# Sequence model block with SSD, pooling, product-key experts, GLA and S5

A Trainium2 kernel in raw Bass, and a series of changes to it. Each change is traced through the code, then its result is given.

Five engine programs run in one block and share a large SBUF arena, `A`, whose regions are reused from stage to stage. The sync engine streams weight tiles into a ring, Tensor multiplies into PSUM banks, Scalar and Vector evacuate and transform, and GpSimd loads constants, reloads `ADA` slots, builds one-hot matrices and rearranges S5 data with DMAs. All cross-engine order comes from named semaphores, several of which share one hardware semaphore at an offset given by `S.base`. On Scalar and Vector, `Turn.do` attaches an increment to each instruction given to it and waits for it at once, counting through `base` outside a loop and through `i`, `per` and `k` inside `tn.loop`.

## The inputs

The reference program's inputs, by name, type and shape:

~~~text
x: float32 [1, 512, 1024]
c: float32 [1, 1024]
w_ada: float32 [1, 1024, 6144]
b_ada: float32 [1, 6144]
norm_mix: float32 [1, 1024]
norm_ffn: float32 [1, 1024]
w_in: float32 [1, 1024, 3088]
pool_w: float32 [1, 4, 128, 128]
pool_b: float32 [1, 4, 128]
pool_scale: float32 [1, 4, 128]
conv_w: float32 [1, 4, 1536]
conv_b: float32 [1, 1536]
dt_bias: float32 [1, 16]
a_log: float32 [1, 16]
d_skip: float32 [1, 16]
ssd_norm: float32 [1, 1024]
w_out: float32 [1, 1536, 1024]
w_query: float32 [1, 1024, 2048]
sub_keys1: float32 [1, 8, 128, 128]
sub_keys2: float32 [1, 8, 128, 128]
expert_down: float32 [1, 16384, 1024]
expert_up: float32 [1, 16384, 1024]
norm_final: float32 [1024]
meta_tokens_2: float32 [16, 1024]
g_mix_pre_2: float32 [1, 1024]
w_in_2: float32 [1, 1024, 6160]
w_gate_up_2: float32 [1, 16, 512]
b_gate_2: float32 [1, 512]
gla_norm_g_2: float32 [1, 4, 256]
w_o_gla_2: float32 [1, 1024, 1024]
a_re_2: float32 [1, 64, 64]
a_im_2: float32 [1, 64, 64]
log_step_2: float32 [1, 64]
b_re_2: float32 [1, 64, 64, 16]
b_im_2: float32 [1, 64, 64, 16]
c_re_2: float32 [1, 64, 16, 64]
c_im_2: float32 [1, 64, 16, 64]
d_skip_2: float32 [1, 1024]
w_glu_2: float32 [1, 1024, 2048]
b_glu_2: float32 [1, 2048]
w_out_2: float32 [1, 1024, 1024]
g_mix_post_2: float32 [1, 1024]
g_ffn_pre_2: float32 [1, 1024]
w_ff1_2: float32 [1, 1024, 4096]
w_ff2_2: float32 [1, 4096, 1024]
g_ffn_post_2: float32 [1, 1024]
~~~

## The kernel

This version passes the check below. Parts that the changes do not touch are left out, as marked.

~~~python
import numpy as np
from contextlib import ExitStack, contextmanager
import concourse.bass as bass
from concourse import mybir
F32 = mybir.dt.float32
U32 = mybir.dt.uint32
ALU = mybir.AluOpType
ACT = mybir.ActivationFunctionType
AX = mybir.AxisListType
P = 128
D, T = 1024, 512
KT = D // P
EPS = 1e-6
POOL_G = 4
HEADS, HD = 16, 64
CH = 128
NCH = T // CH
PH, TOPK, NKEY = 8, 16, 128
SLOTS = PH * TOPK
META = 16
T2 = T + META
GH, DV = 4, 256
GC = 64
GCH = [(0, META)] + [(META + GC * c, GC) for c in range(T // GC)]
S5G, S5H, S5N = 64, 16, 64
SB = 8
NB = T2 // SB
GP = P // S5H
ER = 4
EROUNDS = NKEY // ER
CONST = {}
# ... lines 32 to 37 left out
NCONST = _at
PAR = {}
# ... lines 40 to 45 left out
NPAR = _at
TWO_PI = 2.0 * np.pi
MAGIC = 12582912.0
C1 = 6.28125
C2 = float(np.float32(TWO_PI - 6.28125))
PI_IN = 3.1415925
STAGES = {
# ... lines 53 to 56 left out
NSLOT, SLOT = 4, 2048
SHARED = {
# ... lines 59 to 75 left out
    "dve_events": [("pads", 1), ("h_ready", 8), ("conv_acc", 12), ("pooled", 4), ("dt_x", 1), ("acs", 1), ("aend_x", 1),
# ... lines 77 to 79 left out
                   ("mixed", 1), ("h_mid", 8), ("hn_ready", 8), ("ff1_out", 1), ("h_end", 8), ("fin", 1)],
    "dve_1": [("dte_x", 3), ("seg", 16), ("sc_free", 4), ("ktok", 9), ("s5_WT", 8)],
    "dve_2": [("xdte", 3), ("mdec", 16), ("gate_x", 4), ("sm", 9), ("s5_ang", 8)],
    "dve_3": [("yoff", 6), ("sel", 4), ("st", 32), ("s5_V9", 8)],
    "dve_4": [("ytok", 8), ("b_hot", 128), ("s5_w", 8)],
    "dve_5": [("yt_ready", 8), ("e_w", 128), ("s5_H", 8)],
}
PLACE = {}
# ... lines 88 to 93 left out
class Sems:
    def __init__(self, nc, ctx):
        self.nc, self.ctx, self.made = nc, ctx, {}
    def __getitem__(self, name):
        name = PLACE.get(name, (name, 0))[0]
        if name not in self.made:
            self.made[name] = self.ctx.enter_context(self.nc.semaphore(name))
        return self.made[name]
    def base(self, name):
        return PLACE.get(name, (name, 0))[1]
class Turn:
    def __init__(self, eng, sems, own):
        self.eng, self.sems, self.own = eng, sems, own
        self.base, self.k, self.per, self.i = {}, {}, {}, None
    def do(self, ins, sem=None):
        sem = sem or self.own
        ins.then_inc(self.sems[sem], 1)
        if self.i is None:
            self.base[sem] = self.base.get(sem, 0) + 1
            self.eng.wait_ge(self.sems[sem], self.sems.base(sem) + self.base[sem])
        else:
            self.k[sem] = self.k.get(sem, 0) + 1
            self.eng.wait_ge(self.sems[sem], self.i * self.per[sem] + (self.sems.base(sem) + self.base.get(sem, 0) + self.k[sem]))
    def wait(self, sem, value):
        self.eng.wait_ge(self.sems[sem], self.sems.base(sem) + value)
    @contextmanager
    def loop(self, n, **per):
        with self.eng.Fori(0, n) as i:
            self.i, self.per, self.k = i, per, {}
            yield i
            assert self.k == per, (self.k, per)
        self.i = None
        for sem, m in per.items():
            self.base[sem] = self.base.get(sem, 0) + m * n
def build(nc, io):
    ctx = ExitStack()
    with ctx:
        def sb(name, shape, dt=F32):
            return ctx.enter_context(nc.sbuf_tensor(name, shape, dt))
        S = Sems(nc, ctx)
        ARENA = 49408
        A = sb("arena", [P, ARENA])
        PS = ctx.enter_context(nc.psum_tensor("psum", [P, 4096], F32))
        cst = sb("cst", [P, NCONST])
        par = sb("par", [P, NPAR])
        mod = sb("mod", [P, 48])
        gsc = sb("gsc", [P, 16])
        RS = sb("rs", [P, T2])
        w16 = sb("w16", [P, 256])
        small = sb("small", [P, 336])
        tick = sb("tick", [P, 8])
        RING = 0
        X = NSLOT * SLOT
        XW = KT * T2
        H = X + XW
        R0 = H + XW
        def reg(off, n, parts=P):
            return A[0:parts, off:off + n]
        def con(name, parts=P):
            a, w = CONST[name]
            return cst[0:parts, a:a + w]
        def pr(name, j=None):
            a, w = PAR[name]
            return par[:, a:a + w] if j is None else par[:, a + j:a + j + 1]
        def bank(b, w=512, parts=P):
            return PS[0:parts, b * 512:b * 512 + w]
        def pair(b, parts=P):
            return PS[0:parts, b * 1024:(b + 1) * 1024].rearrange("p (h x) -> p h x", h=2)[:, :, 0:T2 // 2]
        def halves(ap):
            return ap.rearrange("p (h x) -> p h x", h=2)
        def bc(ap, shape):
            return ap.broadcast_to(shape)
# ... lines 166 to 168 left out
        XRAW = R0
        XRW = 4 + T
        CONV = XRAW + 12 * XRW
        Z = CONV + 12 * T
        YMIX = Z + 8 * T
        POOLU = YMIX + 12 * T
        PUW = 16 + T
        PTMP = POOLU + 4 * PUW
        SEL = PTMP + 2 * PUW
        XDTE = SEL + 2048
        CBM = XDTE + 3072
        assert CBM + 1024 <= ARENA
        XDT = XRAW
        MB_ = XRAW + 4096
        PWT = CBM + 1024
        assert PWT + 512 <= ARENA
        YTOK = POOLU
        HST = H
        BTOK = H + 3072
        ADA = POOLU
        CACT = YMIX
        DTB = YMIX + 4 * T
        QT = R0
        KEYS = QT + 16 * T
        SC = KEYS + 2048
        CAND = SC + 2048
        OH = CAND + 2048
        OH2 = OH + 2048
        PV = OH2 + 2048
        PUI = PV + 256
        PIF = PUI + 256
        TV = PIF + 256
        TU = TV + 128
        TF = TU + 3 * 128
        SELX = TF + 2 * 128
        GSTG = R0
        I1T, I2T, GT = X, X + T, X + 2 * T
        AB = X + 3 * T
        ABB = AB + 1024
        YACC = R0
        GRING = YACC + 8 * T
        ACTB = GRING + ER * T
        PROJ = R0
        PQ, PK, PVV, PU, PZG, PZS = (PROJ + T2 * n for n in (0, 4, 8, 16, 24, 32))
        TMP = PROJ + 40 * T2
        LA, DD, EE, QIN, KIN = (TMP + 4 * T2 * n for n in range(5))
        DEC = TMP + 20 * T2
        assert DEC + 36 <= ARENA
        KTOK, VTOK, ST, SM = DD, DD + 512, DD + 1536, LA
        RR = QIN
        UALL, YALL = PROJ, PROJ + 8 * T2
# ... lines 220 to 223 left out
        RSX = COS
        assert S2 + 528 <= ARENA
        XN = H
# ... lines 227 to 229 left out
        BBP = S5A + 192 + 640
        LR, LI, LMG = BBP + 128, BBP + 128 + 576, RSX
        T5 = LI + 576
        assert T5 + 576 <= XN + XW
        FF = R0
        MO = R0 + 32 * T2
# ... lines 236 to 242 left out
        def wslot(s, kt, mcols=P):
            return reg(RING + s * SLOT, kt * mcols).rearrange("p (k m) -> p k m", k=kt)
# ... lines 245 to 254 left out
        UNITS = u
        def load_stage(sp, name):
            nt, kt, parts, w = STAGES[name]
            src = io["w_" + name]
            n = kt * P
            first = name == "in"
            if first:
                for s in range(NSLOT):
                    sp.dma_start(reg(RING + s * SLOT, n), src[s]).then_inc(S[f"w_in{s}"], 16)
            with sp.Fori(1 if first else 0, nt * parts // NSLOT) as i:
                for s in range(NSLOT):
                    sp.wait_ge(S["unit_done"], S.base("unit_done") + i * NSLOT + (units[name] + s - 3))
                    sp.dma_start(reg(RING + s * SLOT, n), src[bass.ds(i * NSLOT + s, 1)].rearrange("o p n -> (o p) n"))\
                      .then_inc(S[f"w_in{s}"], 16)
        def stage_products(pe, name, rhs):
            nt, kt, parts, w = STAGES[name]
            cols = [(0, w)] if w <= 512 else [(0, w // 2), (w // 2, w // 2)]
            with pe.Fori(0, nt // 4) as i:
                for j in range(4):
                    for p in range(parts):
# ... lines 275 to 285 left out
        def evacuate(tn, name, first, n, op):
            parts = STAGES[name][2]
            with tn.loop(n // 4, bank_free=4) as i:
                for j in range(4):
                    tn.wait("unit_done", i * (4 * parts) + (units[name] + parts * (first + j + 1)))
                    op(j, i)
        def ev(tn, name, first):
            tn.base["bank_free"] = 4 + tiles[name] + first
        block = ctx.enter_context(nc.Block())
        @block.sync
        def _(sp):
            load_stage(sp, "in")
            load_stage(sp, "out")
            load_stage(sp, "query")
            def tile(src, i, r):
                return src[r] if i is None else src[bass.ds(i * ER + r, 1)].rearrange("o p n -> (o p) n")
            def load_down(i):
                for r in range(ER):
                    if i is not None:
                        sp.wait_ge(S["e_u"], S.base("e_u") + i * ER + (r - 3))
                    sp.dma_start(reg(RING + r * 1024, 1024), tile(io["down"], i, r)).then_inc(S[f"down_in{r}"], 16)
            def load_gates(i):
                for r in range(ER):
                    if i is not None:
                        sp.wait_ge(S["e_w"], S.base("e_w") + i * ER + (r - 3))
                    sp.dma_start(reg(GRING + r * T, T), tile(io["gates"], i, r)).then_inc(S[f"g_in{r}"], 16)
            def load_up(i):
                for r in range(ER):
                    sp.dma_start(reg(RING + 4096 + r * 1024, 1024), tile(io["up"], i, r)).then_inc(S[f"up_in{r}"], 16)
            sp.wait_ge(S["unit_done"], S.base("unit_done") + units["query"] + 16)
            load_down(None)
            load_up(None)
            for tb in range(4):
                sp.wait_ge(S["g_evac"], S.base("g_evac") + 2 + 32 * (tb + 1))
                sp.dma_start(io["gates"][:, :, tb * P:(tb + 1) * P].rearrange("j i t -> i j t"),
                             reg(GSTG + (tb % 2) * 16384, 16384).rearrange("p (j t) -> p j t", j=P))\
                  .then_inc(S[f"g_stored{tb % 2}"], 16)
            sp.wait_ge(S["g_stored0"], S.base("g_stored0") + 32)
            sp.wait_ge(S["g_stored1"], S.base("g_stored1") + 32)
            load_gates(None)
            with sp.Fori(1, EROUNDS) as i:
                load_down(i)
                load_gates(i)
                sp.wait_ge(S["e_y"], S.base("e_y") + i * 8)
                load_up(i)
            sp.wait_ge(S["e_y"], S.base("e_y") + EROUNDS * 8)
            for name in ("in2", "r2", "ogla", "glu", "out2", "ff1", "ff2"):
                load_stage(sp, name)
        @block.gpsimd
        def _(pool):
            pool.dma_start(cst[:, :], io["consts"]).then_inc(S["small_in"], 16)
            pool.dma_start(par[:, :], io["params"]).then_inc(S["small_in"], 16)
            pool.dma_start(reg(CACT, D), io["c"].broadcast_to([P, D])).then_inc(S["c_in"], 16)
            pool.dma_start(w16[:, :], io["w16"]).then_inc(S["small_in"], 16)
            pool.dma_start(reg(X, KT * T).rearrange("p (k t) -> p k t", k=KT), io["xT"].rearrange("(k p) t -> p k t", p=P))\
                .then_inc(S["x_in"], 16)
            for m in range(8):
                pool.dma_start(reg(ADA + m * 1024, 1024), io["w_ada"][m]).then_inc(S[f"ada_in{m}"], 16)
            with pool.Fori(1, 6) as i:
                for m in range(8):
                    pool.wait_ge(S["mod_done"], S.base("mod_done") + i * 8 + (m - 7))
                    pool.dma_start(reg(ADA + m * 1024, 1024), io["w_ada"][bass.ds(i * 8 + m, 1)]
                                   .rearrange("o p n -> (o p) n")).then_inc(S[f"ada_in{m}"], 16)
            pool.wait_ge(S["mod_done"], S.base("mod_done") + 48)
            pool.dma_start(reg(SEL, 2048, 16), io["sel"]).then_inc(S["sel_in"], 16)
            pool.dma_start(small[0:16, 320:322], io["dtal"]).then_inc(S["sel_in"], 16)
            pool.dma_start(reg(PWT, 512).rearrange("p (g d) -> p g d", g=4), io["pool_w"].rearrange("g c d -> c g d"))\
                .then_inc(S["poolw_in"], 16)
            pool.wait_ge(S["h2_ready"], S.base("h2_ready") + 8)
            pool.dma_start(reg(KEYS, 2048), io["keys"]).then_inc(S["keys_in"], 16)
            pool.dma_start(io["spill"], reg(X, KT * T)).then_inc(S["spilled"], 16)
            A_ = [reg(AB + u_ * 512, 512).rearrange("p (t i) -> p t i", t=4) for u_ in range(2)]
            pool.wait_ge(S["slots_T"], S.base("slots_T") + 8)
            with pool.Fori(0, 64) as i:
                for u_ in range(2):
                    pool.wait_ge(S["g_mm"], S.base("g_mm") + i * 2 + (u_ + 1))
                    nc.gpsimd.tensor_tensor(
                        A_[u_], bc(con("iota").unsqueeze(1), [P, 4, P]),
                        bc(A[:, bass.ds(i * 8 + (I1T + 4 * u_), 4)].unsqueeze(2), [P, 4, P]), ALU.subtract)\
                        .then_inc(S["a_diff"], 1)
                    pool.wait_ge(S["a_diff"], S.base("a_diff") + i * 2 + (u_ + 1))
                    nc.gpsimd.tensor_scalar(A_[u_], A_[u_], 0.0, None, ALU.is_equal).then_inc(S["a_hot"], 1)
            pool.wait_ge(S["g_mm"], S.base("g_mm") + 2 + 128)
            pool.wait_ge(S["spilled"], S.base("spilled") + 16)
            pool.dma_start(reg(X, KT * T), io["spill"]).then_inc(S["unspilled"], 16)
            pool.wait_ge(S["xf_ready"], S.base("xf_ready") + 8)
            pool.dma_start(A[:, X:X + XW].rearrange("p (k t) -> p k t", k=KT)[:, :, 0:META],
                           io["metaT"].rearrange("(k p) t -> p k t", p=P)).then_inc(S["meta_in"], 16)
            pool.dma_start(reg(DEC + 40, 512, 16), io["w_gate_up"]).then_inc(S["gate_in"], 16)
            pool.wait_ge(S["gla_done"], S.base("gla_done") + 1)
            pool.dma_start(io["u_d"].rearrange("t p x -> p t x"),
                           reg(PU, 8 * T2).rearrange("p (t x) -> p t x", t=8)).then_inc(S["u_out"], 16)
            pool.wait_ge(S["u_out"], S.base("u_out") + 16)
            ud = io["u_d"].rearrange("t (m h) (s c) -> s h (t m) c", h=S5H, s=SB)
            for s in range(SB):
                q = SB - 1 - s
                pool.dma_start(A[q * S5H:(q + 1) * S5H, UALL:UALL + S5G * NB].rearrange("p (g c) -> p g c", g=S5G),
                               ud[s]).then_inc(S["uall_in"], 16)
            pool.wait_ge(S["ogla_out"], S.base("ogla_out") + 1)
            pool.dma_start(reg(S5P, 4096), io["s5bc"]).then_inc(S["s5p_in"], 16)
            pool.dma_start(reg(S5A, 192), io["s5a"]).then_inc(S["s5p_in"], 16)
            with pool.Fori(0, 8) as i:
                pool.wait_ge(S["s5_K"], S.base("s5_K") + i * 2 + 2)
                for s in range(SB):
                    q = SB - 1 - s
                    pool.dma_start(
                        A[q * S5H:(q + 1) * S5H, TT_:TT_ + 1024].rearrange("p (g m) -> p g m", g=GP)[:, :, s * S5H:P],
                        A[0:S5H, KALL:KALL + 1024].rearrange("p (g m) -> p g m", g=GP)[:, :, 0:P - s * S5H])\
                        .then_inc(S["T_in"], 16)
            pool.wait_ge(S["s5_y"], S.base("s5_y") + 8)
            yd = io["y_d"].rearrange("t (m h) (s c) -> s h (t m) c", h=S5H, s=SB)
            for s in range(SB):
                pool.dma_start(yd[s], A[s * S5H:(s + 1) * S5H, YALL:YALL + S5G * NB]
                               .rearrange("p (g c) -> p g c", g=S5G)).then_inc(S["y_out"], 16)
            pool.wait_ge(S["y_out"], S.base("y_out") + 16 * SB)
            pool.dma_start(reg(Y8, 8 * T2).rearrange("p (t x) -> p t x", t=8),
                           io["y_d"].rearrange("t p x -> p t x")).then_inc(S["y8_in"], 16)
            pool.wait_ge(S["fin"], S.base("fin") + 1)
            pool.dma_start(io["out"].rearrange("(k p) t -> p k t", p=P),
                           A[:, X:X + XW].rearrange("p (k t) -> p k t", k=KT)[:, :, META:T2]).then_inc(S["stored"], 16)
            pool.wait_ge(S["stored"], S.base("stored") + 16)
        @block.scalar
        def _(act):
            tn = Turn(act, S, "act_own")
            do, wait = tn.do, tn.wait
            sc = nc.scalar
            def act_(out, in_, f, sem=None, **kw):
                do(sc.activation(out, in_, f, **kw), sem)
            def norm_root(out, src_bank, sem, scale=1.0 / D):
                act_(out, src_bank, ACT.Sqrt, sem, scale=scale, bias=EPS)
            wait("small_in", 48)
            wait("c_in", 16)
            act_(reg(CACT, D), reg(CACT, D), ACT.Silu, "cact")
            wait("x_in", 16)
            act_(reg(H, KT * T), reg(X, KT * T), ACT.Square, "sq1")
            wait("ss1", 1)
            norm_root(RS[:, 0:T], bank(7), "rt1")
            wait("h_ready", 8)
            wait("pads", 1)
            wait("dt_mm", 1)
            act_(A[0:16, DTB:DTB + T], bank(7, 512, 16), ACT.Copy, "dt_raw")
            ev(tn, "in", 0)
            evacuate(tn, "in", 0, 12, lambda j, i: act_(
                A[:, bass.ds(i * (4 * XRW) + (XRAW + j * XRW + 4), T)], bank(2 * j), ACT.Copy, "bank_free"))
            evacuate(tn, "in", 12, 8, lambda j, i: act_(
                A[:, bass.ds(i * (4 * T) + (Z + j * T), T)], bank(2 * j), ACT.Silu, "bank_free"))
            for m in range(12):
                wait("conv_acc", m + 1)
                act_(reg(CONV + m * T, T), reg(CONV + m * T, T), ACT.Silu, "conv_out", bias=pr("conv_b", m))
            wait("mod_done", 48)
            evacuate(tn, "in", 20, 4, lambda j, i: act_(
                A[:, bass.ds(i * 0 + (POOLU + j * PUW + 16), T)], bank(2 * j), ACT.Copy, "bank_free"))
# ... lines 438 to 464 left out
            evacuate(tn, "query", 0, 16, lambda j, i: act_(
                A[:, bass.ds(i * (4 * T) + (QT + j * T), T)], bank(2 * j), ACT.Copy, "bank_free"))
            with tn.loop(4, act_own=1, sc_set=4, gate_e=1, slots_T=2) as i:
                wait("sc_mm", i + 1)
                wait("sc_free", i)
                for b in range(4):
                    act_(reg(SC + b * 512, 512), bank(b), ACT.Copy, "sc_set")
                wait("gate_x", i + 1)
                act_(reg(SELX + 256, 128), reg(SELX + 256, 128), ACT.Exp, "gate_e")
                wait("slots_mm", i + 1)
# ... lines 475 to 479 left out
            for tb in range(4):
                if tb >= 2:
                    wait(f"g_stored{tb % 2}", 16)
                with tn.loop(16, g_evac=2) as i:
                    for u_ in range(2):
                        wait("g_mm", i * 2 + (2 + tb * 32 + u_ + 1))
                        stg = reg(GSTG + (tb % 2) * 16384, 16384).rearrange("p (j t) -> p t j", j=P)
                        act_(stg[:, bass.ds(i * 8 + 4 * u_, 4), :],
                             bank(u_).rearrange("p (t j) -> p t j", t=4), ACT.Copy, "g_evac")
            wait("g_stored0", 32)
            wait("g_stored1", 32)
            with tn.loop(EROUNDS, e_g=ER) as i:
                wait("e_y", i * 8)
                for r in range(ER):
# ... lines 494 to 523 left out
            def ev_u(j, i):
                dst = A[:, bass.ds(i * (4 * T2) + (PU + j * T2), T2)].rearrange("p (s c) -> p c s", s=SB)
                for h in range(2):
                    src = bank(2 * j + h, T2 // 2).rearrange("p (c s) -> p c s", s=SB)
                    act_(dst[:, h * NB // 2:(h + 1) * NB // 2, :], src, ACT.Copy, "bank_free" if h else None)
            with tn.loop(2, bank_free=4, act_own=4) as i:
                for j in range(4):
                    wait("unit_done", i * 4 + (units["in2"] + 16 + j + 1))
# ... lines 532 to 557 left out
            act_(reg(LI, 576), reg(LI, 576), ACT.Sin, "s5_e")
            with tn.loop(8, s5_cs=2, s5_W=2, s5_K=2, s5_S=1, s5_y=1) as i:
                wait("s5_ang", i + 1)
                act_(reg(SIN, 528), reg(ANG, 528), ACT.Sin, "s5_cs")
# ... lines 562 to 605 left out
        def _(pe):
            mm = nc.tensor.matmul
            def w_(sem, v):
                pe.wait_ge(S[sem], S.base(sem) + v)
            def tok(off, w=T):
                return lambda k, c0, cw: A[:, off + k * w + c0:off + k * w + c0 + cw]
            def sumsq(src, n, w, out, sem, start=True):
                cols = [(0, w)] if w <= 512 else [(0, w // 2), (w // 2, w // 2)]
                for h, (c0, cw) in enumerate(cols):
                    for k in range(n):
                        last = mm(bank(out + h, cw), ones, reg(src + k * w + c0, cw), start=(k == 0), stop=(k == n - 1))
                last.then_inc(S[sem], 1)
            def drained(name):
                w_("bank_free", 4 + tiles[name] + STAGES[name][0])
            def T_(out, in_, n):
                return nc.tensor.transpose(out, in_, cst[0:n, 0:n])
            w_("small_in", 48)
            def ssd_diag(h):
                w_("mdec", h + 1)
                w_("xdt", 8)
                for c in range(NCH):
                    last = mm(bank(2 + c)[:, (h % 8) * HD:(h % 8 + 1) * HD], reg(MB_ + (h % 2) * T + c * CH, CH),
                              reg(XDT + c * 1024 + h * HD, HD), start=True, stop=True)
                last.then_inc(S["diag_mm"], 1)
# ... lines 630 to 641 left out
            w_("aend_x", 1)
            mm(bank(6)[:, 128:192], cst[0:16, CONST["ones"][0]:CONST["ones"][0] + P], small[0:16, 0:64], start=True,
               stop=True).then_inc(S["acol_mm"], 1)
            w_("conv_out", 12)
# ... lines 646 to 709 left out
            def scores(tb):
                w_("sc_set", 4 * tb)
                for hh in range(16):
                    last = mm(bank(hh // 4)[:, (hh % 4) * P:(hh % 4 + 1) * P], reg(QT + hh * T + tb * P, P),
                              reg(KEYS + hh * P, P), start=True, stop=True)
                last.then_inc(S["sc_mm"], 1)
            scores(0)
            for tb in range(4):
                if tb < 3:
                    scores(tb + 1)
                w_("sel", tb + 1)
                w_("slots_T", 2 * tb)
                for n in range(3):
                    last = T_(bank(4)[:, n * P:(n + 1) * P], reg(SELX + n * P, P), P)
                last.then_inc(S["slots_mm"], 1)
            w_("slots_T", 8)
            with pe.Fori(0, 64) as i:
                for u_ in range(2):
                    pe.wait_ge(S["a_hot"], S.base("a_hot") + i * 2 + (u_ + 1))
                    pe.wait_ge(S["b_hot"], S.base("b_hot") + i * 2 + (u_ + 1))
                    pe.wait_ge(S["g_evac"], S.base("g_evac") + i * 2 + (u_ + 1))
                    for t in range(4):
                        last = mm(bank(u_)[:, t * P:(t + 1) * P], reg(AB + u_ * 512 + t * P, P),
                                  reg(ABB + u_ * 512 + t * P, P), start=True, stop=True)
                    last.then_inc(S["g_mm"], 1)
            w_("g_evac", 130)
            with pe.Fori(0, EROUNDS) as i:
                for r in range(ER):
                    w_(f"down_in{r}", i * 16 + 16)
# ... lines 739 to 812 left out
            swap = con("swap")
            with pe.Fori(0, 8) as i:
                pe.wait_ge(S["s5_WT"], S.base("s5_WT") + i + 1)
                for g in range(GP):
# ... lines 817 to 859 left out
        def _(dve):
            tn = Turn(dve, S, "dve_own")
            do, wait = tn.do, tn.wait
            v = nc.vector
            def tt(out, a, b, op, sem=None):
                do(v.tensor_tensor(out, a, b, op), sem)
            def ts(out, a, s1, s2, op0, op1=None, sem=None):
                do(v.tensor_scalar(out, a, s1, s2, op0, op1) if op1 is not None else
                   v.tensor_scalar(out, a, s1, s2, op0), sem)
            def stt(out, a, s, b, op0, op1, sem=None):
                do(v.scalar_tensor_tensor(out, a, s, b, op0, op1), sem)
            def three(off, a, b=None):
                return reg(off, a * b).rearrange("p (a b) -> p a b", a=a)
            v.memset(tick[:, 0:1], 0.0).then_inc(S["bank_free"], 4)
            v.memset(tick[:, 1:2], 0.0).then_inc(S["g_mm"], 2)
            v.memset(tick[:, 2:3], 0.0).then_inc(S["g_evac"], 2)
            v.memset(tick[:, 3:4], 0.0).then_inc(S["e_acc"], 4)
            tn.base["e_acc"] = 4
            for m in range(12):
                do(v.memset(reg(XRAW + m * XRW, 4), 0.0), "pads" if m == 11 else None)
            wait("small_in", 48)
            wait("cact", 1)
            def mod_row(n):
                wait(f"ada_in{n % 8}", 16 * (n // 8 + 1))
                do(v.tensor_tensor_reduce(out=reg(CACT + 1024, D), in0=reg(ADA + (n % 8) * 1024, D), in1=reg(CACT, D),
                                          scale=1.0, scalar=0.0, op0=ALU.mult, op1=ALU.add,
                                          accum_out=mod[:, n:n + 1]), "mod_done")
            for n in range(16):
                mod_row(n)
# ... lines 889 to 894 left out
            def modulated(out, src, shift0, sem):
                for k in range(KT):
                    stt(reg(out + k * T, T), reg(src + k * T, T), gsc[:, k:k + 1], RS[:, 0:T], ALU.mult, ALU.mult)
                    ts(reg(out + k * T, T), reg(out + k * T, T), mod[:, shift0 + k:shift0 + k + 1], None, ALU.add,
                       sem=sem)
# ... lines 900 to 917 left out
            for g in range(POOL_G):
# ... lines 919 to 926 left out
                ic = CONST["invcnt"][0] + g * 16
                tt(reg(y, 16), reg(cur + 16, 16), cst[:, ic:ic + 16], ALU.mult)
                ts(reg(y + 16, T - 16), reg(cur + 32, T - 16), 1.0 / w, None, ALU.mult)
                tt(reg(y, T), reg(y, T), reg(u0 + 16, T), ALU.subtract, "pooled")
# ... lines 931 to 950 left out
            tt(small[0:16, 0:64].rearrange("p (h c) -> p h c", h=16),
               bc(cst[0:16, 0:16].unsqueeze(2), [16, 16, NCH]), bc(ends.unsqueeze(1), [16, 16, NCH]), ALU.mult, "aend_x")
            wait("acol_mm", 1)
            do(v.tensor_copy(small[:, 0:192], bank(6)[:, 0:192]), "acol_set")
            def cols(ap16, w):
                return bc(ap16.unsqueeze(2), [P, ap16.shape[1], w])
# ... lines 957 to 996 left out
                        tt(m, bank(h % 2).rearrange("p (c l) -> p c l", c=4),
                           bc(ac3[:, :, h:h + 1], [P, 4, P]), ALU.subtract, "seg")
                    if h > 8 * g:
                        wait("dec_e", h)
                        m = reg(MB_ + ((h - 1) % 2) * T, T)
                        tt(m, m, reg(CBM + g * 512, 512), ALU.mult, "mdec")
                wait("diag_mm", 8 * (g + 1))
                for c in range(NCH):
                    y = reg(YTOK + c * 512, 512)
                    if c == 0:
                        if g:
                            wait("yt_mm", 4)
                        do(v.tensor_copy(y, bank(2)), "ytok")
                    else:
                        wait("yoff_mm", 3 * g + c)
                        tt(y.rearrange("p (h d) -> p h d", h=8), bank(6).rearrange("p (h d) -> p h d", h=8),
                           cols(eacs[:, c * 16 + 8 * g:c * 16 + 8 * g + 8], HD), ALU.mult, "yoff")
                        tt(y, y, bank(2 + c), ALU.add, "ytok")
                for m in range(4):
                    k = 4 * g + m
                    wait("yt_mm", k + 1)
                    y = reg(YMIX + (4 + k) * T, T)
                    stt(y, reg(CONV + k * T, T), pr("d_skip", k), bank(m % 2), ALU.mult, ALU.add)
                    tt(y, y, reg(Z + k * T, T), ALU.mult, "yt_ready")
            wait("rt2", 1)
            do(v.reciprocal(RS[:, 0:T], RS[:, 0:T]))
            for k in range(KT):
                y = reg(YMIX + (4 + k) * T, T)
                stt(y, y, pr("ssd_norm", k), RS[:, 0:T], ALU.mult, ALU.mult, "ymix")
            for g in range(POOL_G):
                wait("pool_mm", g + 1)
                ts(reg(YMIX + g * T, T), bank(2 * (g % 2)), pr("pool_b", g), pr("pool_scale", g), ALU.add, ALU.mult,
                   "pool_out")
            ev(tn, "out", 0)
            evacuate(tn, "out", 0, 8, lambda j, i: stt(
                A[:, bass.ds(i * (4 * T) + (X + j * T), T)], bank(2 * j), mod[:, bass.ds(i * 4 + (16 + j), 1)],
                A[:, bass.ds(i * (4 * T) + (X + j * T), T)], ALU.mult, ALU.add, "bank_free"))
            do(v.memset(tick[:, 4:5], 0.0), "x1_ready")
            stt(gsc[:, 0:8], mod[:, 32:40], 1.0, pr("norm_ffn"), ALU.add, ALU.mult)
            wait("rt3", 1)
            do(v.reciprocal(RS[:, 0:T], RS[:, 0:T]))
            modulated(H, X, 24, "h2_ready")
            sg = reg(SELX, 128), reg(SELX + 128, 128), reg(SELX + 256, 128)
            with tn.loop(4, dve_own=167, sc_free=1, gate_x=1, sel=1) as i:
                wait("sc_set", i * 4 + 4)
                for hh in range(16):
                    s = reg(SC + hh * P, P)
                    v0, v1 = reg(PV + hh * 16, 8), reg(PV + hh * 16 + 8, 8)
                    u0, u1 = (reg(PUI + hh * 16 + n, 8).bitcast(U32) for n in (0, 8))
                    do(v.max(v0, s))
                    do(v.max_index(u0, v0, s))
                    do(v.match_replace(s, v0, s, -3.0e38))
                    do(v.max(v1, s))
                    do(v.max_index(u1, v1, s), "sc_free" if hh == 15 else None)
                do(v.tensor_copy(reg(PIF, 256), reg(PUI, 256).bitcast(U32)))
                V4 = reg(PV, 256).rearrange("p (h x k) -> p h x k", h=PH, x=2)
                for h in range(PH):
                    tt(three(CAND + h * 256, 16, 16), bc(V4[:, h, 0, :].unsqueeze(2), [P, 16, 16]),
                       bc(V4[:, h, 1, :].unsqueeze(1), [P, 16, 16]), ALU.add)
                for h in range(PH):
                    s = reg(CAND + h * 256, 256)
                    v0, v1 = reg(TV + h * 16, 8), reg(TV + h * 16 + 8, 8)
                    u0, u1 = (reg(TU + h * 16 + n, 8).bitcast(U32) for n in (0, 8))
                    do(v.max(v0, s))
                    do(v.max_index(u0, v0, s))
                    do(v.match_replace(s, v0, s, -3.0e38))
                    do(v.max(v1, s))
                    do(v.max_index(u1, v1, s))
                wait("slots_mm", i)
                tv3 = three(TV, PH, 16)
                tt(sg[2].rearrange("p (h k) -> p h k", h=PH), tv3, bc(tv3[:, :, 0:1], [P, PH, 16]), ALU.subtract,
                   "gate_x")
                tu = reg(TU, 128).bitcast(U32)
                tr, tc_ = reg(TU + 128, 128).bitcast(U32), reg(TU + 256, 128).bitcast(U32)
                do(v.tensor_scalar(tr, tu, 4, None, ALU.logical_shift_right))
                do(v.tensor_scalar(tc_, tu, 15, None, ALU.bitwise_and))
                do(v.tensor_copy(reg(TF, 256), reg(TU + 128, 256).bitcast(U32)))
                I4 = reg(PIF, 256).rearrange("p (h x k) -> p h x k", h=PH, x=2)
                for x in range(2):
                    for h in range(PH):
                        oh = three(OH + h * 256, 16, 16)
                        tt(oh, bc(con("iota16").unsqueeze(1), [P, 16, 16]),
                           bc(reg(TF + x * 128 + h * 16, 16).unsqueeze(2), [P, 16, 16]), ALU.is_equal)
                        tt(oh, oh, bc(I4[:, h, x, :].unsqueeze(1), [P, 16, 16]), ALU.mult)
                    do(v.tensor_reduce(sg[x], three(OH, 128, 16), AX.X, ALU.add))
                wait("gate_e", i + 1)
                g3 = sg[2].rearrange("p (h k) -> p h k", h=PH)
                do(v.tensor_reduce(small[:, 0:8], g3, AX.X, ALU.add))
                do(v.reciprocal(small[:, 0:8], small[:, 0:8]))
                tt(g3, g3, bc(small[:, 0:8].unsqueeze(2), [P, PH, 16]), ALU.mult, "sel")
            wait("slots_T", 8)
            with tn.loop(64, dve_own=6, b_hot=2) as i:
                for u_ in range(2):
                    wait("g_mm", i * 2 + (u_ + 1))
                    for t in range(4):
                        c = i * 8 + (4 * u_ + t)
                        ts(reg(ABB + u_ * 512 + t * P, P), con("iota"), A[:, bass.ds(c + I2T, 1)],
                           A[:, bass.ds(c + GT, 1)], ALU.is_equal, ALU.mult, "b_hot" if t == 3 else None)
            wait("g_stored0", 32)
            wait("g_stored1", 32)
            do(v.memset(reg(YACC, 8 * T), 0.0))
            with tn.loop(EROUNDS, e_w=ER, e_acc=8) as i:
                for r in range(ER):
                    wait(f"g_in{r}", i * 16 + 16)
# ... lines 1101 to 1114 left out
            def norm2(src, gname, sem, rt, out=XN):
                wait(rt, 1)
                do(v.reciprocal(RS[:, 0:T2], RS[:, 0:T2]))
                for k in range(KT):
                    stt(reg(out + k * T2, T2), reg(src + k * T2, T2), pr(gname, k), RS[:, 0:T2], ALU.mult, ALU.mult, sem)
# ... lines 1120 to 1189 left out
            def reduced(x, t, n):
                ts(t, x, 1.0 / TWO_PI, MAGIC, ALU.mult, ALU.add)
                ts(t, t, MAGIC, None, ALU.subtract)
                stt(x, t, -C1, x, ALU.mult, ALU.add)
                stt(x, t, -C2, x, ALU.mult, ALU.add)
                ts(x, x, -PI_IN, PI_IN, ALU.max, ALU.min)
# ... lines 1196 to 1209 left out
            reduced(r(PH5), t0_, 64)
            do(v.memset(tick[:, 4:5], 0.0), "s5_x")
            kk = bc(con("kk").unsqueeze(1), [P, S5G, SB + 1])
            t3 = lambda off: three(off, S5G, SB + 1)
# ... lines 1214 to 1217 left out
            reduced(reg(LR, 576), reg(T5, 576), 576)
            do(v.memset(tick[:, 4:5], 0.0), "s5_x")
            wait("s5_e", 5)
            a1, a2, a3 = reg(T5, 64), reg(T5 + 64, 64), reg(T5 + 128, 64)
# ... lines 1222 to 1239 left out
            PB, QB, PC, QC = (S5P + 1024 * n for n in range(4))
# ... lines 1241 to 1251 left out
            def part(off, n, i, a):
                return A[:, bass.ds(i * n + off, n)].rearrange("p (g h) -> p g h", g=GP)
            wait("uall_in", 16 * SB)
            with tn.loop(8, dve_own=51, s5_WT=1, s5_ang=1, s5_V9=1, s5_w=1, s5_H=1) as i:
                lr, li = part(LR, 72, i, 9), part(LI, 72, i, 9)
                pb, qb, pc, qc = (part(o, 128, i, 16) for o in (PB, QB, PC, QC))
# ... lines 1258 to 1261 left out
                def outer(out, l, b, n, sem=None):
                    for g in range(GP):
                        tt(out[:, g], bc(l[:, g, 0:n].unsqueeze(2), [P, n, S5H]), bc(b[:, g, :].unsqueeze(1), [P, n, S5H]),
                           ALU.mult, sem if g == GP - 1 else None)
# ... lines 1266 to 1275 left out
                reduced(reg(ANG2, 528), reg(T5, 528), 528)
                do(v.memset(tick[:, 4:5], 0.0), "s5_ang")
                wait("s5_Wmm", i + 1)
                outer(v9, lr, pc, SB + 1)
# ... lines 1280 to 1302 left out
            def residual(src, gname, rt, sem):
                wait(rt, 1)
                do(v.reciprocal(RS[:, 0:T2], RS[:, 0:T2]))
                for k in range(KT):
                    s = reg(src + k * T2, T2)
                    stt(s, s, pr(gname, k), RS[:, 0:T2], ALU.mult, ALU.mult)
                    tt(reg(X + k * T2, T2), reg(X + k * T2, T2), s, ALU.add, sem)
            residual(MO, "g_mix_post", "rt7", "h_mid")
            norm2(X, "g_ffn_pre", "hn_ready", "rt8")
            with tn.loop(32, dve_own=1) as i:
                wait("bank_free", i + (5 + tiles["ff1"]))
                f = A[:, bass.ds(i * T2 + FF, T2)]
                tt(f, f, f, ALU.mult)
            do(v.memset(tick[:, 4:5], 0.0), "ff1_out")
            residual(MO, "g_ffn_post", "rt9", "h_end")
            do(v.memset(tick[:, 4:5], 0.0), "fin")
        pass
def constants():
    c = np.zeros((P, NCONST), np.float32)
    def put(name, a):
        o, w = CONST[name]
        c[:, o:o + w] = a
# ... lines 1325 to 1343 left out
    put("nsgn", np.where(n < h, 1.0, -1.0)[:, None])
    sel = np.zeros((16, 16, P), np.float32)
    sel[np.arange(16), np.arange(16), :] = 1.0
    return c, sel.reshape(16, 2048)
def tiled(w, kt=8):
    K, M = w.shape
    return np.ascontiguousarray(w.reshape(K // (kt * P), kt, P, M // P, P).transpose(3, 0, 2, 1, 4)
                                .reshape(M // P * (K // (kt * P)), P, kt * P))
def feat(v):
    return v.reshape(-1, P).T
def kernel(**inp):
# ... lines 1355 to 1360 left out
    arr = {}
    arr["consts"], arr["sel"] = constants()
    arr["params"] = np.ascontiguousarray(np.concatenate([
        feat(i["norm_mix"][0]), feat(i["norm_ffn"][0]), feat(i["norm_final"]), feat(i["ssd_norm"][0]),
# ... lines 1365 to 1406 left out
    io = {n: nc.dram_tensor(f"in_{n}", a.shape, F32, kind="ExternalInput").ap() for n, a in arr.items()}
    io["out"] = nc.dram_tensor("out_0", (D, T), F32, kind="ExternalOutput").ap()
    for n, shape in (("gates", (NKEY, P, T)), ("spill", (P, KT * T)), ("u_d", (8, P, T2)), ("y_d", (8, P, T2))):
        io[n] = nc.dram_tensor(f"scratch_{n}", shape, F32, kind="Internal").ap()
# ... lines 1411 to 1414 left out
~~~

## The check

Each version is built for the chip and then run in the instruction-level simulator with its race detector on. The run must end, and the outputs must be finite and agree with the reference within bounds. A version can fail by a data race (a PSUM bank conflict among them), a semaphore race, a deadlock, NaN or inf, wrong values, a read of memory that it has not written, or a refusal by the build. The simulator fills memory that was never written with NaN and refuses most reads of bytes that still belong to an earlier tile.

## Change 1, to the kernel above

~~~diff
--- before.py
+++ after.py
@@ -333,6 +333,9 @@
                 load_stage(sp, name)
         @block.gpsimd
         def _(pool):
+            def alone(sem, value):
+                pool.wait_ge(S["small_in"], 48)
+                pool.wait_ge(S[sem], S.base(sem) + value)
             pool.dma_start(cst[:, :], io["consts"]).then_inc(S["small_in"], 16)
             pool.dma_start(par[:, :], io["params"]).then_inc(S["small_in"], 16)
             pool.dma_start(reg(CACT, D), io["c"].broadcast_to([P, D])).then_inc(S["c_in"], 16)
@@ -343,7 +346,7 @@
                 pool.dma_start(reg(ADA + m * 1024, 1024), io["w_ada"][m]).then_inc(S[f"ada_in{m}"], 16)
             with pool.Fori(1, 6) as i:
                 for m in range(8):
-                    pool.wait_ge(S["mod_done"], S.base("mod_done") + i * 8 + (m - 7))
+                    alone("mod_done", i * 8 + (m - 7))
                     pool.dma_start(reg(ADA + m * 1024, 1024), io["w_ada"][bass.ds(i * 8 + m, 1)]
                                    .rearrange("o p n -> (o p) n")).then_inc(S[f"ada_in{m}"], 16)
             pool.wait_ge(S["mod_done"], S.base("mod_done") + 48)
@@ -363,7 +366,7 @@
                         A_[u_], bc(con("iota").unsqueeze(1), [P, 4, P]),
                         bc(A[:, bass.ds(i * 8 + (I1T + 4 * u_), 4)].unsqueeze(2), [P, 4, P]), ALU.subtract)\
                         .then_inc(S["a_diff"], 1)
-                    pool.wait_ge(S["a_diff"], S.base("a_diff") + i * 2 + (u_ + 1))
+                    alone("a_diff", i * 2 + (u_ + 1))
                     nc.gpsimd.tensor_scalar(A_[u_], A_[u_], 0.0, None, ALU.is_equal).then_inc(S["a_hot"], 1)
             pool.wait_ge(S["g_mm"], S.base("g_mm") + 2 + 128)
             pool.wait_ge(S["spilled"], S.base("spilled") + 16)
@@ -384,7 +387,7 @@
             pool.wait_ge(S["ogla_out"], S.base("ogla_out") + 1)
             pool.dma_start(reg(S5P, 4096), io["s5bc"]).then_inc(S["s5p_in"], 16)
             pool.dma_start(reg(S5A, 192), io["s5a"]).then_inc(S["s5p_in"], 16)
-            with pool.Fori(0, 8) as i:
+            for i in range(8):
                 pool.wait_ge(S["s5_K"], S.base("s5_K") + i * 2 + 2)
                 for s in range(SB):
                     q = SB - 1 - s
@@ -1037,7 +1040,7 @@
             do(v.reciprocal(RS[:, 0:T], RS[:, 0:T]))
             modulated(H, X, 24, "h2_ready")
             sg = reg(SELX, 128), reg(SELX + 128, 128), reg(SELX + 256, 128)
-            with tn.loop(4, dve_own=167, sc_free=1, gate_x=1, sel=1) as i:
+            for i in range(4):
                 wait("sc_set", i * 4 + 4)
                 for hh in range(16):
                     s = reg(SC + hh * P, P)
~~~

A helper `alone` puts a `small_in` wait before GpSimd's `mod_done` and `a_diff` waits, and the `T_in` copy loop and Vector's top-k loop become Python loops. Two things are to be checked: whether `Turn.do`, now counting through `base`, waits for the values that `dve_own`, `sc_free`, `gate_x` and `sel` reach, and whether `small_in` reaches 48 without any DMA issued behind `alone`.

Outside a loop `do` adds one to `base[sem]` and waits for `S.base(sem)` plus that count, so every wait equals the number of increments issued. A top-k turn makes 79 + 1 + 8 + 40 + 3 + 34 + 2 = 167 plain steps and one each on `sc_free`, `gate_x` and `sel`. Four written-out turns leave `base` higher by 668, 4, 4 and 4, which is the `m * n` that `tn.loop` would add. The next loop, `tn.loop(64, dve_own=6, b_hot=2)`, therefore starts from the true count.

The `small_in` increments come from the DMAs for `cst`, `par` and `w16`, 16 each. All three stand before the `ADA` loop and no wait precedes them on GpSimd, so 48 is reached without anything behind `alone`. The counter only rises, so all 40 calls there and the 128 at `a_diff` pass on it, and the second wait in each has the value of the line it replaces. The `T_in` loop now waits for `s5_K` at 2, 4, up to 16, with eight copies per turn.

Verdict: it passes the check.

Result: the version passed the check.

## Change 2, on top of change 1

~~~diff
--- before.py
+++ after.py
@@ -387,7 +387,7 @@
             pool.wait_ge(S["ogla_out"], S.base("ogla_out") + 1)
             pool.dma_start(reg(S5P, 4096), io["s5bc"]).then_inc(S["s5p_in"], 16)
             pool.dma_start(reg(S5A, 192), io["s5a"]).then_inc(S["s5p_in"], 16)
-            for i in range(8):
+            with pool.Fori(0, 8) as i:
                 pool.wait_ge(S["s5_K"], S.base("s5_K") + i * 2 + 2)
                 for s in range(SB):
                     q = SB - 1 - s
@@ -1040,7 +1040,7 @@
             do(v.reciprocal(RS[:, 0:T], RS[:, 0:T]))
             modulated(H, X, 24, "h2_ready")
             sg = reg(SELX, 128), reg(SELX + 128, 128), reg(SELX + 256, 128)
-            for i in range(4):
+            with tn.loop(4, dve_own=167, sc_free=1, gate_x=1, sel=1) as i:
                 wait("sc_set", i * 4 + 4)
                 for hh in range(16):
                     s = reg(SC + hh * P, P)
~~~

The `T_in` copy loop and Vector's top-k loop become hardware loops again, while the two `alone` calls on GpSimd stay. Two things are to be checked: whether each turn of the top-k body makes exactly the 167 `dve_own` steps that `tn.loop` declares, and whether `alone` in the `ADA` loop can always pass, with all three `small_in` DMAs issued ahead of it.

In the top-k body the first search makes 16 × 5 = 80 steps, one of which goes to `sc_free`, leaving 79. The index copy makes 1, the candidate sums 8, the second search 8 × 5 = 40, the shift, mask and copy 3, the two one-hot passes 2 × 17 = 34, and the sum with its reciprocal 2. That is 167 on `dve_own`, and `sc_free`, `gate_x` and `sel` get one each. In the loop `do` waits for `i * 167` plus the base plus `k`, so each turn takes up where the last ended, and `assert self.k == per` holds.

`alone` waits for 48 on `small_in`. The DMAs for `cst`, `par` and `w16` give 16 each, and all stand ahead of the `ADA` loop with no wait before them. The second wait asks for `i * 8 + (m - 7)`, so the first reload needs one `mod_done`, which `mod_row(0)` makes from a slot loaded before the loop. No call waits for a DMA behind itself. The `T_in` loop asks for `s5_K` at 2, 4, up to 16.

Verdict: it passes the check.

Result: the version passed the check.

## Change 3, on top of change 1

~~~diff
--- before.py
+++ after.py
@@ -346,7 +346,7 @@
                 pool.dma_start(reg(ADA + m * 1024, 1024), io["w_ada"][m]).then_inc(S[f"ada_in{m}"], 16)
             with pool.Fori(1, 6) as i:
                 for m in range(8):
-                    alone("mod_done", i * 8 + (m - 7))
+                    pool.wait_ge(S["mod_done"], S.base("mod_done") + i * 8 + (m - 7))
                     pool.dma_start(reg(ADA + m * 1024, 1024), io["w_ada"][bass.ds(i * 8 + m, 1)]
                                    .rearrange("o p n -> (o p) n")).then_inc(S[f"ada_in{m}"], 16)
             pool.wait_ge(S["mod_done"], S.base("mod_done") + 48)
~~~

In GpSimd's `ADA` reload loop the call of `alone` becomes a plain wait on `mod_done`, leaving `alone` only at `a_diff`. Two things are to be checked: whether the first `tensor_tensor` reading `con("iota")`, which precedes any `small_in` wait on GpSimd, is ordered after the load of `cst`, and whether `mod_done` alone keeps each `ADA` slot from being overwritten before `mod_row` has read it.

`con("iota")` lies in `cst`, whose DMA is one of the three that bring `small_in` to 48. Vector passes `wait("small_in", 48)` before its first `mod_row`, and `mod_row` raises `mod_done`. GpSimd waits for `mod_done` in the `ADA` loop and then for all 48 with `pool.wait_ge(S["mod_done"], S.base("mod_done") + 48)`. The first `tensor_tensor` stands behind that line, so the load is ordered before its read through Vector, without a `small_in` wait on GpSimd.

`mod_row(n)` reads slot `n % 8` and raises `mod_done` by one, and `do` waits for that increment. The reload of slot `m` in turn `i` brings row `i * 8 + m` and waits for `i * 8 + (m - 7)`, which is `(i - 1) * 8 + m + 1`: the count once row `(i - 1) * 8 + m`, the slot's previous content, has been read. Slot 0 in turn 1 waits for 1, after `mod_row(0)`; slot 7 in turn 2 waits for 16, after `mod_row(15)`. The removed `small_in` wait guarded no `ADA` bytes, so each slot is still read before it is overwritten.

Verdict: it passes the check.

Result: the version passed the check.
